# A change to a kernel

A Trainium2 kernel in Tile. Each change is traced through the code before it is run; then its result is given, and at the end why.

## The inputs

From the reference program:

~~~python
D_MODEL = 1024
BATCH = 1
SEQ = 256
DEPTH = 2
DN_ALPHA = (2.0 * DEPTH) ** 0.25
DN_BETA = (8.0 * DEPTH) ** -0.25
LN_EPS = 1e-5
NEG_INF = -1e30
D_FF = 256 * ((8 * D_MODEL // 3 + 255) // 256)
MACARON_WEIGHT = 0.5
CONV_CH = D_MODEL
CONV_WIDTH = 31
SSM_D_INNER = D_MODEL
SSM_HEAD_DIM = 64
SSM_HEADS = SSM_D_INNER // SSM_HEAD_DIM
SSM_GROUPS = 4
SSM_HEADS_PER_GROUP = SSM_HEADS // SSM_GROUPS
SSM_STATE = 128
SSM_CONV_WIDTH = 4
SSM_CHUNK = 256
SSM_CONV_DIM = SSM_D_INNER + 2 * SSM_GROUPS * SSM_STATE
NSA_HEAD_DIM = 64
NSA_HEADS = D_MODEL // NSA_HEAD_DIM
NSA_KV_HEADS = 4
NSA_GQA = NSA_HEADS // NSA_KV_HEADS
CMP_LEN = 32
CMP_STRIDE = 16
CMP_HIDDEN = 2 * NSA_HEAD_DIM
SEL_BLOCK = 64
N_SELECT = 16
WINDOW = 512
Q_BLOCK = 64
FORCED_SCORE = 1e4
ROPE_THETA = 10000.0
N_BRANCH = 3
A_IN = 2 * CONV_CH
B_IN = 2 * SSM_D_INNER + 2 * SSM_GROUPS * SSM_STATE + SSM_HEADS
C_IN = NSA_HEADS * NSA_HEAD_DIM + 6 * NSA_KV_HEADS * NSA_HEAD_DIM + 3 * NSA_HEADS
~~~

The reference program's inputs, by name, type and shape:

~~~text
x: float32 [1, 256, 1024]
c: float32 [1, 1024]
ada_w: float32 [2, 1024, 9216]
ada_b: float32 [2, 9216]
ln_g: float32 [2, 3, 1024]
ln_b: float32 [2, 3, 1024]
ffn_w_gate: float32 [2, 2, 1024, 2816]
ffn_w_up: float32 [2, 2, 1024, 2816]
ffn_w_down: float32 [2, 2, 2816, 1024]
w_in: float32 [2, 1024, 10816]
conv_a_w: float32 [2, 31, 1024]
conv_a_b: float32 [2, 1024]
norm_a_g: float32 [2, 1024]
norm_a_b: float32 [2, 1024]
w_a_out: float32 [2, 1024, 1024]
ssm_conv_w: float32 [2, 4, 2048]
ssm_conv_b: float32 [2, 2048]
ssm_dt_bias: float32 [2, 16]
ssm_a_log: float32 [2, 16]
ssm_d: float32 [2, 16]
ssm_norm_w: float32 [2, 1024]
w_b_out: float32 [2, 1024, 1024]
cmp_pe_k: float32 [2, 32, 64]
cmp_pe_v: float32 [2, 32, 64]
cmp_k_w1: float32 [2, 2048, 128]
cmp_k_w2: float32 [2, 128, 64]
cmp_v_w1: float32 [2, 2048, 128]
cmp_v_w2: float32 [2, 128, 64]
w_c_out: float32 [2, 1024, 1024]
w_o: float32 [2, 1024, 1024]
~~~

## The kernel

This version passes the check below. Parts that the changes do not touch are left out, as marked.

~~~python
from contextlib import ExitStack, contextmanager
import re
import numpy as np
import concourse.bass as bass
import concourse.tile as tile
from concourse import mybir
from concourse._compat import with_exitstack
F32 = mybir.dt.float32
F32R = mybir.dt.float32r
BF16 = mybir.dt.bfloat16
AF = mybir.ActivationFunctionType
ALU = mybir.AluOpType
AX = mybir.AxisListType
PSUM = bass.MemoryType.PSUM
P = 128
T = 256
D = 1024
KT = D // P
L = 2
# ... lines 20 to 27 left out
UNIT = 8
SPLIT = 8
GELU_C = 0.7978845608028654
VEC = {}
NVEC = 0
for _n, _w in (("ln_g", 24), ("ln_b", 24), ("conv_a_b", 8), ("norm_a_g", 8), ("norm_a_b", 8),
               ("conv_a_w", 8 * TAPS), ("ssm_conv_w", 16 * STAPS), ("ssm_conv_b", 16), ("ssm_norm_w", 8),
               ("ssm_d", 8), ("dt_bias", 1), ("a_log", 1), ("pe_k", 16), ("pe_v", 16), ("k_w2", 128), ("v_w2", 64)):
    VEC[_n] = (NVEC, _w)
# ... lines 37 to 43 stand in the diff
CSB = {}
NCSB = 0
for _n, _w in (("ident", 128), ("up", 128), ("lo", 384), ("cmp", 256)):
    CSB[_n] = (NCSB, _w)
    NCSB += _w
SETS = {}
for _i, _s in enumerate(((AF.Exp, AF.Tanh), (AF.Silu,), (AF.Sqrt,))):
# ... lines 51 to 56 left out
WAIT = 0.6
# ... lines 58 to 60 left out
    shape = tuple(shape)
    if shape not in _grids:
# ... lines 63 to 66 left out
def regroup(g, pattern, sizes):
    left, right = [re.findall(r"\([^)]*\)|\S+", side) for side in pattern.split("->")]
# ... lines 69 to 78 left out
class Buf:
    def __init__(self, pool, tag, shape, dt, name, psum):
        self.pool, self.tag, self.shape, self.dt, self.name, self.psum = pool, tag, tuple(shape), dt, name, psum
# ... lines 82 to 84 left out
        self.end = 0.0
# ... lines 86 to 90 left out
class View:
# ... lines 92 to 103 left out
    def rearrange(self, pattern, **sizes):
        return self._next(lambda a: a.rearrange(pattern, **sizes), regroup(self.g, pattern, sizes))
    def to_broadcast(self, shape):
        return self._next(lambda a: a.to_broadcast(shape), np.broadcast_to(self.g, shape))
    def bitcast(self, dt):
        return self._next(lambda a: a.bitcast(dt), self.g, dt)
    def window(self, offset, dims):
        shape = [self.shape[0]] + [n for _, n in dims]
        last = offset + sum(s * (n - 1) for s, n in dims)
# ... lines 113 to 134 left out
class Op:
    __slots__ = ("eng", "key", "cost", "fn", "seq", "deps", "users", "wait", "ready", "start", "end", "bufs", "table", "main", "lab")
class Plan:
# ... lines 138 to 141 left out
    def buf(self, pool, tag, shape, dt, name, kind=None, psum=False):
# ... lines 143 to 145 left out
    def rec(self, eng, cost, fn, outs, ins, key, table=None, extra=()):
        o = Op()
        o.eng, o.key, o.cost, o.fn, o.seq, o.table = eng, key, cost, fn, len(self.ops), table
# ... lines 149 to 181 left out
        o.ready = 0.0
# ... lines 183 to 187 left out
    def schedule(self, fifo, caps, kinds):
# ... lines 189 to 206 left out
        while len(out) < len(self.ops):
            best = None
            for e, (t, avail) in engines.items():
# ... lines 210 to 237 left out
                elif pick and e in ("ACT", "DVE"):
                    end = min(pick[0] + WAIT, pick[0] + pick[3].cost)
# ... lines 240 to 250 left out
            s, _, _, o = best
# ... lines 252 to 266 left out
            o.start, o.end = s, s + cost
            eng[0] = o.end
            if o.main:
                pos = max(pos, o.key)
            if o.eng == "DMA":
                o.end += 1.1
            out.append(o)
            for b in o.bufs:
                b.left -= 1
                b.end = max(b.end, o.end + LAT[o.eng])
                if not b.left and b.tag in caps:
                    free[b.tag].append(b.end)
                    if b.kind in kinds:
                        used[b.kind] -= 1
            for u, lat in o.users:
                u.wait -= 1
                u.ready = max(u.ready, o.end + lat)
                if not u.wait:
                    engines[u.eng][1].append(u)
        self.time = max(e[0] for e in engines.values())
        return out
RUSH = 20000
LEAD = 64
CONV = 670
# ... lines 291 to 300 stand in the diff
    TMP = 12
    RAW = 6
    WHI = 4
    WLO = 4
    def __init__(self, ctx, tc, a):
        super().__init__()
# ... lines 307 to 309 left out
        self.pools = {
            "one": pool("one", 1), "raw": pool("raw", self.RAW), "whi": pool("whi", self.WHI), "wlo": pool("wlo", self.WLO),
# ... lines 312 to 315 left out
        self.tile_no = 0
# ... lines 317 to 320 left out
        self.last = []
# ... lines 322 to 325 left out
    def key(self):
        return self.tile_no if self.keyed is None else self.keyed
# ... lines 328 to 332 left out
    def one(self, shape, name, dt=F32, tag=None):
        tag = tag or name
        self.slots[tag] = 1
        return self.buf(self.pools["one"], tag, shape, dt, name)
    def two(self, shape, name, dt=F32):
        self.slots[name] = 2
        return self.buf(self.pools["m2"], name, shape, dt, name)
    def some(self, shape, name, n):
        self.slots[name] = n
        return self.buf(self.pools[f"m{n}"], name, shape, F32, name)
    def big8(self, name, dt=F32, shape=(P, KT, T)):
        return self.buf(self.pools["b8"], "b8", shape, dt, name)
    def mm_bank(self, name="mm"):
        return self.buf(self.pools["mm"], "mm", (P, 512), F32, name, psum=True)
    def x_bank(self, name="x", kind="misc"):
        return self.buf(self.pools["x"], "x", (P, 512), F32, name, kind=kind, psum=True)
    def t256(self, name, dt=F32):
        return self.buf(self.pools["t"], "t", (P, T), dt, name)
# ... lines 351 to 353 left out
    def c(self, name):
        o, w = CST[name]
        return self.cst[:, o:o + w]
# ... lines 357 to 359 left out
    def op(self, eng, cost, fn, outs, ins, key=None, table=None, extra=()):
        return self.rec(eng, cost, fn, outs, ins, self.key() if key is None else key, table, extra)
    def mm(self, out, lhsT, rhs, start, stop, key=None):
        m, n = lhsT.n, rhs.n
        if lhsT.dt == F32:
            cost = max(n, 128 if m > 64 else 64) * 1.667e-3 + 0.005
        elif lhsT.dt == F32R:
            cost = max(n, 256 if m > 64 else 128) / 2400 + 0.0025
        else:
            cost = max(n, 64) / 2400 + 0.0025
        return self.op("PE", cost, lambda: self.nc.tensor.matmul(real(out), lhsT=real(lhsT), rhs=real(rhs),
                                                          start=start, stop=stop), [out], [lhsT, rhs], key)
    def trans(self, out, in_, ident, key=None):
# ... lines 373 to 375 left out
        return sum(0.06 for s in scalars if isinstance(s, View))
    def tt(self, out, a, b, op, key=None):
        self.op("DVE", 0.068 + 1.0417e-3 * out.n,
                lambda: self.nc.vector.tensor_tensor(real(out), real(a), real(b), op), [out], [a, b], key)
    def ts(self, out, a, s1, s2, op0, op1=None, key=None):
        rate = 1.03e-3 if a.buf.psum else 0.523e-3
        def fn():
            if s2 is None:
                self.nc.vector.tensor_scalar(real(out), real(a), real(s1), None, op0)
            else:
                self.nc.vector.tensor_scalar(real(out), real(a), real(s1), real(s2), op0, op1)
        self.op("DVE", 0.068 + rate * out.n + self.ap_cost(s1, s2), fn, [out], [a, s1, s2], key)
    def stt(self, out, a, s, b, op0, op1, key=None, accum_out=None):
# ... lines 389 to 394 left out
    def red(self, out, a, op, key=None):
        self.op("DVE", 0.068 + 1.03e-3 * a.n, lambda: self.nc.vector.tensor_reduce(real(out), real(a), AX.X, op),
                [out], [a], key)
    def recip(self, out, a, key=None):
        self.op("DVE", 0.068 + 6.25e-3 * out.n, lambda: self.nc.vector.reciprocal(real(out), real(a)), [out], [a], key)
    def cp(self, out, a, key=None):
        self.op("DVE", 0.068 + (1.03e-3 if a.buf.psum else 0.523e-3) * out.n,
                lambda: self.nc.vector.tensor_copy(real(out), real(a)), [out], [a], key)
    def act(self, out, a, f, key=None, scale=None, bias=None, accum_out=None, extra=()):
        def fn():
            k = {n: real(x) for n, x in (("scale", scale), ("bias", bias), ("accum_out", accum_out)) if x is not None}
            self.nc.scalar.activation(real(out), real(a), f, **k)
        cost = (0.05 if a.buf.psum else 0.093) + 0.8333e-3 * out.n
        cost += sum(0.093 for x in (scale, bias, accum_out) if isinstance(x, View))
        self.op("ACT", cost, fn, [out, accum_out], [a, scale, bias], key, SETS.get(f), extra)
    def zero(self, out, key=None):
        self.op("POOL", 0.04 + 0.83e-3 * out.n, lambda: self.nc.gpsimd.memset(real(out), 0.0), [out], [], key)
    def fill(self, out, x):
        self.op("DVE", 0.1, lambda: self.nc.vector.memset(real(out), x), [out], [])
    def dma(self, out, src, nbytes, key=None):
# ... lines 415 to 417 left out
    def unit(self, u, native):
        raw = self.buf(self.pools["raw"], "raw", (P, UNIT * P), F32, "raw")
        base = u * UNIT
        src = self.a["ws"][u]
# ... lines 422 to 447 left out
    def triple(self, out, wh, wl, xh, xl, start, stop, key, moving=False):
# ... lines 449 to 461 left out
    def main(self, o):
        o.main = True
        self.last.append(o)
    def pair(self, out, wh, wl, xh, start, moving=False):
# ... lines 466 to 471 left out
        self.main(self.op("PE", 2 * (n / 2400 + 0.0025), fn, [out], [wh, wl, xh], self.tile_no - 1))
    def single(self, out, wh, xl, stop, moving=False):
# ... lines 474 to 478 left out
        self.main(self.op("PE", n / 2400 + 0.0025, fn, [out], [wh, xl], self.tile_no - 1))
    def mm3(self, out, xh, xl, n):
        for k in range(n):
            i = self.tile_no
# ... lines 483 to 489 left out
    def setup(self):
        nc = self.nc
        cb = self.big8("cb", shape=(P, D))
        self.dma(cb, bass.AP(tensor=self.a["c"].tensor, offset=self.a["c"].offset, ap=[[0, P], [1, D]]), P * D * 4, -999)
        self.sc = self.one((P, D), "sc")
        self.act(self.sc, cb, AF.Silu)
        self.adab = self.one((P, L, 72), "adab")
# ... lines 497 to 502 stand in the diff
        for l in range(L):
            self.modbuf[l] = self.one((P, 72), f"modraw{l}")
            self.mod[l] = self.one((P, 72), f"mod{l}")
    def setup_late(self):
        self.cst = self.one((P, NCST), "cst")
        self.dma(self.cst, self.a["cst"], P * NCST * 4, 200)
        self.csb = self.one((P, NCSB), "csb", BF16)
        self.dma(self.csb, self.a["csb"], P * NCSB * 2, 200)
        self.oh = self.one((P, 16), "oh", F32R)
        self.act(self.oh, self.c("onehot"), AF.Copy, key=300)
    def ada_raw(self, l, i, key):
        raw = self.big8("ada", shape=(P, 2, D))
        self.dma(raw, self.a["ada"][l, i], P * 2 * D * 4, key)
        return raw
    def ada(self, l, t0, key, t1=None, raw=None):
        t1 = t0 + 1 if t1 is None else t1
        raw = raw or self.ada_raw(l, t0 // 2, key - 30)
        for j, t in enumerate((t0, t1)):
            s = slice(t, t + 1)
            self.stt(raw[:, j], raw[:, j], 1.0, self.sc, ALU.mult, ALU.mult, key=key, accum_out=self.modbuf[l][:, s])
            self.tt(self.mod[l][:, s], self.modbuf[l][:, s], self.adab[:, l, s], ALU.add, key=key)
    def modcol(self, l, sub, which):
        o = sub * 24 + which * 8
        return self.mod[l][:, o:o + 8]
    def prep_in(self, l, sub, g, b):
        new = lambda n: self.one((P, 8), n, tag=f"{n}{sub % 2}")
        A, B, ag, ab = new("A"), new("B"), new("ag"), new("ab")
        self.ts(A, self.modcol(l, sub, 1), 1.0, None, ALU.add)
        self.tt(B, A, b, ALU.mult)
        self.tt(B, B, self.modcol(l, sub, 0), ALU.add)
        self.tt(A, A, g, ALU.mult)
        self.ts(ag, g, ALPHA, None, ALU.mult)
        self.ts(ab, b, ALPHA, None, ALU.mult)
        return A, B, ag, ab
    def u_alloc(self):
        self.uh = self.big8("uh", F32R)
        self.ul = self.big8("ul", F32R)
        self.ha = self.big8("ha")
    def u_tile(self, k, xk, A, B):
        u = self.t256("u")
        self.act(self.uh[:, k], xk, AF.Identity, bias=B, scale=A)
        self.act(u, xk, AF.Identity, bias=B, scale=A)
        self.tt(self.ul[:, k], u, self.uh[:, k], ALU.subtract)
    def rstd(self, var, tag="rs"):
        sd = self.t256("sd")
        self.act(sd, var, AF.Sqrt, bias=self.eps)
        rs = self.one((P, T), tag)
        self.recip(rs, sd)
        return rs
    def res_begin(self, l, sub):
        self.r = self.big8("r")
        self.end = l == L - 1 and sub == 2
        if not self.end:
            self.prep_next(l, sub)
            self.p = self.big8("p", shape=(P, KT, T + 2))
            self.ts(self.p[:, :, T], self.A, -1.0, None, ALU.mult)
            self.cp(self.p[:, :, T + 1], self.B)
        if self.end:
            self.st = self.x_bank("st", None)
        self.mb = self.x_bank("mb", None)
        self.vb = self.x_bank("vb", None)
    def res_add(self, d, y, gc):
        if not self.end:
            return self.res_part(d, y, gc)
        r = self.r
        add = lambda o, a, b: self.tt(o, a, b, ALU.add)
        def square(k):
            sq = self.t256("sq")
            self.act(sq, r[:, k], AF.Square)
            return sq
        with self.at(self.tile_no - RUSH if d == KT - 1 else None):
            if d > 3:
                self.tt(self.ha[:, d], self.ha[:, d], self.shift, ALU.subtract, key=self.tile_no - 30)
            self.stt(r[:, d], y, gc[:, d:d + 1], self.ha[:, d], ALU.mult, ALU.add)
            if d == 1:
                self.sum = self.t256("sum")
                add(self.sum, r[:, 0], r[:, 1])
            elif d == 2:
                add(self.sum, self.sum, r[:, 2])
            elif d == 3:
                add(self.sum, self.sum, r[:, 3])
                self.mm(self.st[:, :T], self.ones, self.sum, True, True)
                self.shift = self.one((P, T), "shift")
                self.ts(self.shift, self.st[:, :T], 2.0, None, ALU.mult)
                for k in range(4):
                    self.tt(r[:, k], r[:, k], self.shift, ALU.subtract)
                sq = [square(k) for k in range(4)]
                add(sq[0], sq[0], sq[1])
                add(sq[2], sq[2], sq[3])
                add(sq[0], sq[0], sq[2])
                self.mm(self.vb[:, :T], self.ones, sq[0], True, False)
            elif d == 4:
                self.sq = square(d)
            elif 4 < d < KT - 1:
                sq = square(d)
                add(self.sq, self.sq, sq)
                if d == 5:
                    self.sum = self.t256("sum")
                    add(self.sum, r[:, 4], r[:, 5])
                else:
                    add(self.sum, self.sum, r[:, 6])
                    self.mm(self.mb[:, :T], self.ones, self.sum, True, False)
                    self.mm(self.vb[:, :T], self.ones, self.sq, False, False)
            elif d == KT - 1:
                sq = square(d)
                self.mm(self.mb[:, :T], self.ones, r[:, d], False, True)
# ... lines 609 to 644 stand in the diff
            with self.at(base + CHAIN[2] + CHAIN[3] * k):
                self.tt(r[:, k], r[:, k], self.rs, ALU.mult)
# ... lines 647 to 653 stand in the diff
            for b in banks:
                i = self.tile_no
                self.main(self.mm(b, self.wt(native=True), self.p[:, k], k == 0, k == KT - 1, key=i))
        return [self.fix(b) for b in banks]
    def fix(self, b):
        col = self.some((P, 2), "col", 8)
        self.cp(col, b[:, T:])
        t = self.t256("fix")
        self.stt(t, self.mean, col[:, 0:1], b[:, :T], ALU.mult, ALU.add)
        self.tt(t, t, self.rs, ALU.mult)
        return t, col[:, 1:2]
    def res_end(self, l, sub):
        if not self.end:
            return self.norm()
        r, mean = self.r, self.mb[:, :T]
        g = self.v("ln_g")[:, sub * 8:sub * 8 + 8]
        b = self.v("ln_b")[:, sub * 8:sub * 8 + 8]
        with self.at(self.tile_no - RUSH):
            self.act(self.warm, self.eps, AF.Sqrt, extra=[self.last[-4]])
            v = self.t256("v")
            self.act(v, mean, AF.Square)
            self.tt(v, self.vb[:, :T], v, ALU.subtract)
            rs = self.rstd(v)
        for k in range(KT):
            s = slice(k, k + 1)
            with self.at(self.tile_no - RUSH + 1 + k):
                self.tt(r[:, k], r[:, k], mean, ALU.subtract)
                self.tt(r[:, k], r[:, k], rs, ALU.mult)
                self.act(r[:, k], r[:, k], AF.Identity, bias=b[:, s], scale=g[:, s])
                self.dma(self.a["out"][:, k], r[:, k], P * T * 4)
    def prep_next(self, l, sub):
        if l == L - 1 and sub == 2:
            return
        g = self.v("ln_g")[:, sub * 8:sub * 8 + 8]
        b = self.v("ln_b")[:, sub * 8:sub * 8 + 8]
        nl, ns = (l, sub + 1) if sub < 2 else (l + 1, 0)
        self.A, self.B, self.ag, self.ab = self.prep_in(nl, ns, g, b)
    def hidden(self, f, g, u, gb=None, ub=None):
        sg = self.t256("sg")
        self.act(sg, g, AF.Silu, bias=gb)
        h = self.t256("h")
# ... lines 695 to 705 left out
    def ffn_up(self, nf, ready=None):
# ... lines 707 to 720 left out
        for k in range(KT):
# ... lines 722 to 727 left out
            if k == KT - 3:
                self.act(self.warm, self.eps, AF.Silu, extra=[self.last[-1]], key=self.tile_no - RUSH)
# ... lines 730 to 733 left out
    def ffn(self, l, sub, ada, ready=None):
        base = self.tile_no
        ada = list(ada)
        first = ADA0 if ready else ADA
        step = (2 * NF * KT + 4 * NF + 24 - first) / max(len(ada), 1)
        ada = [(base + first + i * step, x) for i, x in enumerate(ada)]
        def side():
            while ada and ada[0][0] - 30 <= self.tile_no:
                k, (al, t) = ada.pop(0)
                self.ada(al, t, k)
        nf = FIRST[2 * l + sub // 2]
        self.ffn_up(nf, ready)
        side()
        for f in range(nf, NF):
            m = self.mm_bank()
            self.proj(m[:, :T])
            self.proj(m[:, T:])
            self.hidden(f, m[:, :T], m[:, T:])
            side()
        gc = self.one((P, 8), "gc")
        for d in range(KT):
            m = self.mm_bank()
            self.mm3(m[:, :T], lambda f: self.hh[f // 8][:, f % 8], lambda f: self.hl[f // 8][:, f % 8], NF)
            if d == 0:
                self.res_begin(l, sub)
                self.ts(gc, self.modcol(l, sub, 2), 0.5, None, ALU.mult)
            self.res_add(d, m[:, :T], gc)
            side()
        while ada:
            k, (al, t) = ada.pop(0)
            self.ada(al, t, k)
        self.res_end(l, sub)
    def mixer(self, l, ada=()):
        z = self.early(4)
        self.mix_v()
        self.mix_small()
        self.mix_a(z)
        self.mix_c(l)
        self.gates("g2")
        self.mix_x()
# ... lines 774 to 786 stand in the diff
        self.V = self.one((P, 2, 512), "V")
        b = [self.x_bank(f"v{i}", None) for i in range(2)]
        late = []
        for k in range(KT):
            wh, wl = self.wt(4)
            for t in range(2):
# ... lines 793 to 800 left out
        for t in range(2):
            self.act(self.V[:, t], b[t], AF.Copy)
    def mix_small(self):
        one = self.one
        m = self.mm_bank()
        self.proj(m[:, :T])
        sm = self.t256("sm")
        self.act(sm, m[:, :T], AF.Identity, bias=self.v("dt_bias"))
        na = one((P, 1), "na")[0:16]
        self.act(na, self.v("a_log")[0:16], AF.Exp)
        self.ts(na, na, -1.0, None, ALU.mult)
        tb = self.x_bank("smt")
        for t in range(2):
            self.trans(tb[:, t * P:t * P + P], sm[:, t * P:t * P + P], self.c("ident"))
        tv = tb[:, :T].rearrange("p (t c) -> p t c", t=2)
        self.smt = smt = one((P, 2, 80), "smt")
        gate, dt, x = smt[:, :, 0:48], smt[:, :, 64:80], tv[:, :, 64:80]
        self.act(gate, tv[:, :, 0:48], AF.Tanh, scale=0.5)
        new = lambda n: one((P, 32), n).rearrange("p (t c) -> p t c", t=2)
        e, s_, p = new("spe"), new("sps"), new("spp")
        self.act(e, x, AF.Abs)
        self.act(e, e, AF.Exp, scale=-1.0)
        self.ts(dt, x, 0.0, None, ALU.max)
        self.ts(gate, gate, 0.5, 0.5, ALU.mult, ALU.add)
        self.ts(s_, e, 2.0, None, ALU.add)
# ... lines 826 to 828 left out
        self.ts(p, e, 1.0 / 15, None, ALU.mult)
# ... lines 830 to 833 left out
        self.gcm = one((P, 2, 16), "gcm")
        self.cp(self.gcm, gate.rearrange("p t (h b) -> p t h b", b=3)[:, :, :, 0])
        self.ts(self.gcm[:, 0], self.gcm[:, 0], self.c("late"), None, ALU.mult)
        with self.at(self.tile_no + 60):
            tri = self.c("tri")
            ab = self.x_bank("acs")
            self.mm(ab[0:16, :T], smt[:, 0, 64:80], tri, True, False)
            self.mm(ab[0:16, P:T], smt[:, 1, 64:80], tri[:, :P], False, True)
            acs = self.t256("acs")[0:16]
            self.ts(acs, ab[0:16, :T], na, None, ALU.mult)
            self.acr = acr = one((P, 384), "acr", F32R)
            self.zero(acr.bitcast(F32))
            for o, i in ((slice(0, T), slice(0, T)), (slice(T, 384), slice(P, T))):
                self.act(acr[0:16, o], acs[:, i], AF.Copy)
                self.tt(acr[32:48, o], acs[:, i], acr[0:16, o], ALU.subtract)
            nb = self.x_bank("nac")
            for t in range(2):
# ... lines 851 to 870 stand in the diff
        self.zero(S[64:, :1024].rearrange("p (g t) -> p g t", g=4)[:, :, T - 1:T])
        Sg = S[:, :1024].rearrange("p (i g t) -> p i g t", i=2, g=2)
        mv = m.rearrange("p (i t) -> p i t", i=2)
        for g in range(2):
            r = slice(g * 64, g * 64 + 64)
            self.act(Sg[0:64, :, g, :], mv[r], AF.Copy)
            self.cp(Sg[64:, :, g, 0:T - 1], mv[r, :, 1:])
        X = self.big8("X", shape=(P, 64, 16))
        pe = self.v("pe_v" if which else "pe_k")[:, None, :].to_broadcast([P, 64, 16])
        self.tt(X, S.window(0, [(16, 64), (2, 16)]), pe, ALU.add)
        return X
    def compress(self, X, w1):
        hb = self.x_bank("hid")
        for j in range(16):
            self.several(0.25, [(hb[w * 64:w * 64 + 64, :P], X[w][:, :, j], w1[w][:, j], j == 0, j == 15)
                                for w in range(2)])
        h = self.t256("gh")[:, :P]
        self.act(h, hb[:, :P], AF.Copy)
        t = self.t256("gt")[:, :P]
        self.tt(t, h, h, ALU.mult)
        self.ts(t, t, 0.044715, 1.0, ALU.mult, ALU.add)
        self.tt(t, t, h, ALU.mult)
        self.act(t, t, AF.Tanh, scale=GELU_C)
        self.stt(h, t, 1.0, h, ALU.add, ALU.mult)
        tb = self.x_bank("gT")
        self.trans(tb[:, :P], h, self.c("ident"))
        at = self.one((P, P), "at")
        self.ts(at, tb[:, :P], 0.5, None, ALU.mult)
# ... lines 899 to 905 stand in the diff
            for par in range(2):
                r = slice(par * 64, par * 64 + 64)
                dst = self.kcz[r, hf].window(16 * par, [(320, 2), (160, 2), (1, 16)])
                src = krc[r, 32 * hf:32 * hf + 32].rearrange("p (g n) -> p g n", g=2)[:, :, None, :]
                self.cp(dst, src.to_broadcast([64, 2, 2, 16]))
        self.vz = []
        for hf in range(2):
            ex = self.t256("ex")[:, :P]
            self.cp(ex.rearrange("p (g r n) -> p g r n", g=2, r=4),
                    at[:, 64 + 32 * hf:96 + 32 * hf].rearrange("p (g n) -> p g n", g=2)[:, :, None, :]
                    .to_broadcast([P, 2, 4, 16]))
            vb = self.x_bank("vcmp")
            self.mm(vb[:, :64], ex, self.v("v_w2"), True, True)
            vz = self.one((P, 8, 64), f"vz{hf}")
            self.tt(vz, vb[:, None, :64].to_broadcast([P, 8, 64]),
                    self.c("bmask")[:, :, None].to_broadcast([P, 8, 64]), ALU.mult)
            self.vz.append(vz)
    def mix_c(self, l):
        w1 = []
        for w in range(2):
            t = self.big8("w1", shape=(P, 16, P))
            self.dma(t, self.a["w1"][l, w], P * 16 * P * 4, key=self.tile_no - 30)
            w1.append(t)
        X = []
        for w in range(2):
            m = self.mm_bank("kc")
            self.proj(m[:, :T])
            self.proj(m[:, T:])
            X.append(self.windows(m, w))
        self.compress(X, w1)
        self.kd = self.big8("kd", shape=(P, 2, 2, 512))
        for kind in range(2):
            m = self.mm_bank("kk")
# ... lines 939 to 947 stand in the diff
        for i in range(0, KT, 2):
# ... lines 949 to 956 stand in the diff
        self.pct = []
        with self.at(pos):
            for hf in range(2):
                self.pct.append(self.attend_cmp(hf))
        steps = [(2 * i + e, t) for i in range(HEADS // 2) for t in range(2) for e in range(2)]
        self.pts = [None, None]
        span = self.tile_no - 16 - pos
        for i, (h, t) in enumerate(steps):
            with self.at(pos + 4 + i * span / len(steps)):
                self.attend_step(h, t)
    def attend_cmp(self, hf):
        two = self.two
        ident = self.c("ident")
        sb = self.x_bank("cs")
        for j in range(4):
            self.mm(sb[:, :T], self.kcz[:, hf, j * P:j * P + P], self.q[:, 4 * hf + j], j == 0, False)
        self.mm(sb[:, :T], self.cb("ident"), self.cb("cmp"), False, True)
        st = self.t256("st")
        self.act(st, sb[:, :T], AF.Copy)
        tb = self.x_bank("ct")
        for t in range(2):
            self.trans(tb[:, t * P:t * P + P], st[:, t * P:t * P + P], ident)
# ... lines 979 to 981 left out
        e = self.t256("ce")
        ev = e.rearrange("p (a n) -> p a n", n=16)
        self.tt(ev, tv, mx[:, :, None].to_broadcast([P, 16, 16]), ALU.subtract)
        self.act(e, e, AF.Exp, scale=0.125)
# ... lines 986 to 990 left out
        self.tt(ev, ev, sm[:, :, None].to_broadcast([P, 16, 16]), ALU.mult)
        pb = self.x_bank("cp")
        for t in range(2):
            self.trans(pb[:, t * P:t * P + P], e[:, t * P:t * P + P], ident)
        pct = self.one((P, T), f"pct{hf}")
        self.act(pct, pb[:, :T], AF.Copy)
        return pct
    def attend_step(self, h, t):
        two = self.two
        gates = self.smt[:, :, 0:48].rearrange("p t (h b) -> p t h b", b=3)
        idb, up, ident = self.cb("ident"), self.cb("up"), self.c("ident")
        g = h // 4
        rows = slice(h % 2 * 64, h % 2 * 64 + 64)
        kd = self.kd[rows, h // 8, (g + h) % 2]
# ... lines 1005 to 1028 left out
        pt = self.some((P, 512), "pt", 3)
# ... lines 1030 to 1045 left out
        if t:
            i = h // 2
            if 0 in NATIVE:
                self.oh_, self.ol_ = self.q, None
                self.act(self.q[:, i], self.ob[:, :T], AF.Copy)
                return
            if i == 0:
                self.oh_, self.ol_ = self.big8("oh", F32R), self.big8("ol", F32R)
            self.act(self.oh_[:, i], self.ob[:, :T], AF.Copy)
            self.tt(self.ol_[:, i], self.ob[:, :T], self.oh_[:, i], ALU.subtract)
    def mix_a(self, z):
        one = self.one
        self.ca = ca = self.big8("ca")
        cw = self.v("conv_a_w").rearrange("p (a b) -> p a b", b=TAPS)
        cbias = one((P, 8), "cbias")
        self.ts(cbias, self.v("conv_a_b"), 2.0, None, ALU.mult)
        end = self.tile_no + CONV
        for i in range(KT):
            ap = one((P, TAPS - 1 + T), f"ap{i}")
            self.zero(ap[:, :TAPS - 1])
            if i < 2:
                (y, yb), (g, gb) = z[2 * i:2 * i + 2]
                self.ts(gb, gb, 0.5, None, ALU.mult)
                self.ts(y, y, yb, None, ALU.add)
# ... lines 1070 to 1074 left out
            th = self.t256("th")
            self.act(th, g, AF.Tanh, scale=0.5, bias=gb)
            self.stt(ap[:, TAPS - 1:], th, 1.0, y, ALU.add, ALU.mult)
            k0 = self.tile_no
            lo = k0 + 8
            lo = self.convk = max(lo, getattr(self, "convk", 0)) if i else lo
            hi = lo + (end - lo) / (KT - i)
            self.convk = hi
            acc = [ca[:, i], self.t256("acc2")]
            self.act(acc[0], ap[:, :T], AF.Identity, bias=cbias[:, i:i + 1], scale=cw[:, i, 0:1], key=lo)
            self.act(acc[1], ap[:, 1:1 + T], AF.Copy, scale=cw[:, i, 1:2], key=lo)
            for j in range(2, TAPS):
                a = acc[j % 2]
                self.stt(a, ap[:, j:j + T], cw[:, i, j:j + 1], a, ALU.mult, ALU.add,
                         key=lo + (hi - lo) * j / TAPS)
            self.tt(acc[0], acc[0], acc[1], ALU.add, key=hi)
            self.act(acc[0], acc[0], AF.Copy, scale=0.5, key=hi)
    def conv_end(self):
        r = self.ca
# ... lines 1094 to 1112 stand in the diff
        for k in range(KT):
            x = r[:, k]
            t = self.t256("th")
            with self.at(pos - TAIL[3] + TAIL[4] * k):
                self.tt(x, x, rs, ALU.mult)
                self.act(x, x, AF.Identity, bias=gb[:, 8 + k:9 + k], scale=gb[:, k:k + 1])
# ... lines 1119 to 1123 left out
                self.act(hi[:, k], x, AF.Copy)
                self.tt(lo[:, k], x, hi[:, k], ALU.subtract)
        return hi, lo
    def mix_x(self):
        one = self.one
        sw = one((P, 16, STAPS), "sw")
        self.ts(sw.rearrange("p a b -> p (a b)"), self.v("ssm_conv_w"), 0.5, None, ALU.mult)
        sb = one((P, 16), "sbias")
        self.ts(sb, self.v("ssm_conv_b"), 0.5, None, ALU.mult)
        self.xs = self.big8("xs")
        self.xdt = self.big8("xdt", shape=(P, 2, D))
        bc = self.big8("bc")
        self.cbt = [None] * 4
        for i in range(16):
# ... lines 1138 to 1143 left out
            self.act(xp[:, STAPS - 1:], m[:, i % 2 * T:i % 2 * T + T], AF.Copy)
            acc = self.t256("acc")
            self.act(acc, xp[:, :T], AF.Identity, bias=sb[:, i:i + 1], scale=sw[:, i, 0:1])
            for j in range(1, STAPS):
                self.stt(acc, xp[:, j:j + T], sw[:, i, j:j + 1], acc, ALU.mult, ALU.add)
            th = self.t256("th")
            self.act(th, acc, AF.Tanh)
            o = self.xs[:, i] if i < 8 else bc[:, i - 8]
            self.stt(o, th, 1.0, acc, ALU.add, ALU.mult)
            if i < 8:
                tb = self.x_bank("xt")
                for t in range(2):
                    self.trans(tb[:, t * P:t * P + P], o[:, t * P:t * P + P], self.c("ident"))
# ... lines 1157 to 1160 left out
            elif i >= 12:
# ... lines 1162 to 1165 left out
                t = one((P, 384), f"cbt{g}")
                self.act(t, cb[:, :384], AF.Copy)
                self.cbt[g] = t
    def mix_z(self):
        self.zs = self.big8("zs")
        for i in range(0, KT, 2):
# ... lines 1172 to 1174 left out
            for j in range(2):
                zz = self.t256("zz")
                self.act(zz, m[:, j * T:j * T + T], AF.Copy, scale=0.5)
                th = self.t256("th")
                self.act(th, zz, AF.Tanh)
                self.stt(self.zs[:, i + j], th, 1.0, zz, ALU.add, ALU.mult)
    def ssd(self):
        ms = self.x_bank("ms", "tb")
        nw = self.v("ssm_norm_w")
        lo = self.cb("lo")
        idb = self.cb("ident")
        span = self.tile_no - 16 - self.ssd0
        exs = [None, None]
        for h in range(HEADS):
            with self.at(self.ssd0 + h * span / HEADS):
                i = h // 2
                eb = self.x_bank("eb", "sb")
                self.mm(eb[:, :384], self.oh[:, h:h + 1].to_broadcast([P, P]), self.acr, True, False)
                self.mm(eb[:, :P], idb, lo[:, :P], False, False)
                self.mm(eb[:, T:384], idb, lo[:, :P], False, True)
                ex = self.some((P, 512), "pt", 3)[:, :384]
                self.act(ex[:, :T], eb[:, :T], AF.Exp, bias=self.nac[:, h:h + 1])
                self.act(ex[:, T:], eb[:, T:384], AF.Exp, bias=self.nac[:, 16 + h:17 + h])
# ... lines 1198 to 1201 left out
                yb = self.x_bank("yb", "ob")
                rows = [slice(0, 64), slice(64, P)]
                col = lambda e: slice((h - 1 + e) * 64, (h + e) * 64)
                self.several(0.76, [(yb[rows[e], :T], self.xdt[:, 0, col(e)], exs[e][:, :T], True, False)
                                    for e in range(2)] +
                             [(yb[rows[e], P:T], self.xdt[:, 1, col(e)], exs[e][:, T:], False, True) for e in range(2)])
# ... lines 1208 to 1217 stand in the diff
            return self.xs, None, rs
        hi = self.big8("ybh", F32R)
        low = self.big8("ybl", F32R)
        for i in range(KT):
            x = self.xs[:, i]
            self.act(hi[:, i], x, AF.Copy, scale=nw[:, i:i + 1])
            self.stt(low[:, i], x, nw[:, i:i + 1], hi[:, i], ALU.mult, ALU.subtract)
        return hi, low, rs
    def gates(self, name):
        g = self.big8(name)
        setattr(self, name, g)
        for i in range(0, KT, 2):
# ... lines 1230 to 1232 left out
            self.act(g[:, i:i + 2], m.rearrange("p (a b) -> p a b", a=2), AF.Tanh, scale=0.5)
    def merge(self, step, yh, yl, rs=None, th=None):
        gates = getattr(self, th)
        if step == 0:
            self.mg = self.big8("mg")
        if step == 2:
            self.mgh, self.mgl = self.mg, None
            if 3 not in NATIVE:
                self.mgh = self.big8("mgh", F32R)
                self.mgl = self.big8("mgl", F32R)
        for d in range(0, KT, 2):
# ... lines 1244 to 1246 left out
            for j in range(2):
# ... lines 1248 to 1254 left out
                if rs is not None:
                    self.tt(t, t, rs, ALU.mult)
                self.tt(g, g, t, ALU.add)
                if step == 2 and 3 in NATIVE:
                    self.act(g, g, AF.Copy, scale=0.5)
                elif step == 2:
                    self.act(self.mgh[:, d + j], g, AF.Copy, scale=0.5)
                    self.stt(self.mgl[:, d + j], g, 0.5, self.mgh[:, d + j], ALU.mult, ALU.subtract)
# ... lines 1263 to 1270 left out
    def start(self):
        self.setup()
        self.x = self.big8("x")
        A = self.one((P, 8), "A", tag="A0")
        self.u_alloc()
        raws = []
        def raw(k):
            n = 2 * FIRST[0] * k - LEAD - FRONT
            raws.append(self.ada_raw(0, k, n))
            self.dma(self.x[:, k], self.a["x"][:, k], P * T * 4, n + 1)
        for k in range(NRAW):
            raw(k)
        def ready(k):
            if k + NRAW < KT:
                raw(k + NRAW)
            self.ada(0, 8 + k, -100 + k, k, raws[k])
            self.ts(A[:, k:k + 1], self.mod[0][:, 8 + k:9 + k], 1.0, None, ALU.add, key=-100 + k)
            with self.at(-100 + k):
                self.u_tile(k, self.x[:, k], A[:, k:k + 1], self.mod[0][:, k:k + 1])
            if k == KT - 1:
                for d in range(KT):
                    self.act(self.ha[:, d], self.x[:, d], AF.Copy, scale=ALPHA, key=200)
        return ready
    def load_vec(self, l):
        self.vec = self.one((P, NVEC), "vec")
        self.dma(self.vec, self.a["vec"][l], P * NVEC * 4, self.tile_no + 100)
    def run(self):
# ... lines 1298 to 1306 stand in the diff
        self.mixer(1)
        self.ffn(1, 2, pairs(1, 64, 72))
@with_exitstack
def tile_net(ctx: ExitStack, tc: tile.TileContext, aps):
    net = Net(ctx, tc, aps)
    net.run()
    net.emit()
def _consts():
    c = {}
# ... lines 1316 to 1324 stand in the diff
    sgn = np.where(i % 64 < 32, -1.0, 1.0)[:, None]
    for pos, a, b in ((np.arange(T), "cos", "sin"), (np.tile(np.arange(16) * 16 + 31, 4), "ccos", "csin")):
        ang = (pos.astype(f32)[None, :] * inv[i % 32][:, None]).astype(f32)
        c[a] = np.cos(ang.astype(np.float64))
        c[b] = np.sin(ang.astype(np.float64)) * sgn
    c["bmask"] = (i[:, None] // 16 == np.arange(8)[None, :])
# ... lines 1331 to 1334 left out
    b["ident"] = np.eye(P)
    up = np.where(i[None, :] > i[:, None], NEG, 0.0)
    z = np.zeros((P, P))
# ... lines 1338 to 1352 left out
def _pack(inp):
    inp = {k: np.asarray(v) for k, v in inp.items()}
    tiles, vecs, w1 = [], [], []
    for l in range(L):
        def ffn(i):
            g = _blocks(inp["ffn_w_gate"][l, i])
            u = _blocks(inp["ffn_w_up"][l, i])
            gu = np.stack([g, u], 1)
            n = FIRST[2 * l + i]
            tiles.append(gu[:n].reshape(2 * n, KT, P, P).transpose(1, 0, 2, 3).reshape(-1, P, P))
            tiles.append(gu[n:].reshape(-1, P, P))
            tiles.append(_blocks(inp["ffn_w_down"][l, i]).reshape(-1, P, P))
        ffn(0)
        w = inp["w_in"][l]
        aa = np.stack([_blocks(w[:, 0:1024]), _blocks(w[:, 1024:2048])], 1)
        tiles.append(aa[:2].reshape(4, KT, P, P).transpose(1, 0, 2, 3).reshape(-1, P, P))
# ... lines 1369 to 1410 left out
        vecs.append(np.concatenate([v[n] for n in VEC], 1))
        w1.append(np.stack([inp[n][l].reshape(16, P, P).transpose(1, 0, 2) for n in ("cmp_k_w1", "cmp_v_w1")]))
    ws = np.concatenate(tiles, 0)
    ws = ws.reshape(-1, UNIT, P, P).transpose(0, 2, 1, 3).reshape(-1, P, UNIT * P)
    ada = inp["ada_w"].transpose(0, 2, 1).reshape(L, 72, P, D)
    order = [t for k in range(8) for t in (8 + k, k)] + list(range(16, 72))
    ada = np.stack([ada[0][order]] + [ada[l] for l in range(1, L)])
    ada = ada.reshape(L, 36, 2, P, D).transpose(0, 1, 3, 2, 4)
# ... lines 1419 to 1444 left out
~~~

## The check

Each version is built for the chip and then run in the instruction-level simulator with its race detector on. The run must end, and the outputs must be finite and agree with the reference within bounds. A version can fail by a data race, a semaphore race, a deadlock, NaN or inf, wrong values, a read of memory that it has not written, or a refusal by the build. The simulator fills memory that was never written with NaN and refuses most reads of bytes that still belong to an earlier tile. Tile gives a tile its slot at its first write; tiles of one tag take their slots in the order in which the code first writes them, while other ready work may be reordered; a deadlock over slots is found when the kernel is built.

## Change 1, to the kernel above

~~~diff
--- before.py
+++ after.py
@@ -37,7 +37,7 @@
     NVEC += _w
 CST = {}
 NCST = 0
-for _n, _w in (("ident", 128), ("perm", 128), ("tri", 256), ("cos", 256), ("sin", 256), ("ccos", 64), ("csin", 64),
+for _n, _w in (("ident", 128), ("tri", 256), ("cos", 256), ("sin", 256), ("ccos", 64), ("csin", 64),
                ("bmask", 8), ("late", 1), ("onehot", 16)):
     CST[_n] = (NCST, _w)
     NCST += _w
@@ -291,10 +291,14 @@
 FIRST = (8, 2, 2, 2)
 CHAIN = (-8, 0, 16, 2)
 ADA = 80
+HA = 80
+SPLITA = 44
+STEP0 = 24
+COUNT = (3, 3, 2, 2, 0)
 NATIVE = (0,)
 TAIL = (60, 2, 44, 36, 4)
 FRONT = 6
-NRAW = 3
+NRAW = 2
 ADA0 = 150
 class Net(Plan):
     BIG = 10
@@ -497,6 +501,8 @@
         self.dma(self.adab, self.a["adab"], P * L * 72 * 4, -LEAD - 4)
         self.ones = self.one((P, P), "ones")
         self.fill(self.ones, 1.0 / D)
+        self.mean32 = self.one((P, P), "mean32")
+        self.fill(self.mean32, 1.0 / 32)
         self.eps = self.one((P, 1), "eps")
         self.fill(self.eps, EPS)
         self.warm = self.one((P, 1), "warm")
@@ -609,36 +615,27 @@
                 self.mm(self.vb[:, :T], self.ones, sq, False, True)
     def res_part(self, d, y, gc):
         r = self.r
-        add = lambda o, a, b: self.tt(o, a, b, ALU.add)
         with self.at(self.tile_no + CHAIN[0] if d == KT - 1 else None):
             self.stt(r[:, d], y, gc[:, d:d + 1], self.ha[:, d], ALU.mult, ALU.add)
             self.act(self.p[:, d, :T], r[:, d], AF.Copy, scale=self.A[:, d:d + 1])
-            if d == KT - 1:
-                self.mm(self.mb[:, :T], self.ones, r[:, d], False, True)
-            elif d in (1, 5):
-                self.sum = self.t256("sum")
-                add(self.sum, r[:, d - 1], r[:, d])
-            elif d in (2, 3, 6):
-                add(self.sum, self.sum, r[:, d])
-            if d in (3, 6):
-                self.mm(self.mb[:, :T], self.ones, self.sum, d == 3, False)
+            if d % 4 == 3:
+                self.partial(self.mb, [r[:, k] for k in range(d - 3, d + 1)], d > 3)
     def norm(self):
         base, r = self.tile_no, self.r
         with self.at(base + CHAIN[0]):
             self.act(self.warm, self.eps, AF.Sqrt, extra=[self.last[-4]])
             mean = self.mean = self.t256("mean")
-            self.act(mean, self.mb[:, :T], AF.Copy)
+            self.act(mean, self.combine(self.mb), AF.Copy)
         sq = {}
         for k in range(KT):
             with self.at(base + CHAIN[1] + k):
                 self.tt(r[:, k], r[:, k], mean, ALU.subtract)
                 sq[k] = self.t256("sq")
                 self.act(sq[k], r[:, k], AF.Square)
-                if k % 2:
-                    self.tt(sq[k], sq[k], sq[k - 1], ALU.add)
-                    self.mm(self.vb[:, :T], self.ones, sq[k], k == 1, k == KT - 1)
+                if k % 4 == 3:
+                    self.partial(self.vb, [sq[i] for i in range(k - 3, k + 1)], k > 3)
         with self.at(base + CHAIN[1] + KT):
-            self.rs = self.rstd(self.vb[:, :T])
+            self.rs = self.rstd(self.combine(self.vb))
             self.u_alloc()
         for k in range(KT):
             s = slice(k, k + 1)
@@ -647,7 +644,7 @@
                 self.u_tile(k, r[:, k], self.A[:, s], self.B[:, s])
         for k in range(KT):
             s = slice(k, k + 1)
-            self.act(self.ha[:, k], r[:, k], AF.Identity, bias=self.ab[:, s], scale=self.ag[:, s], key=base + 40)
+            self.act(self.ha[:, k], r[:, k], AF.Identity, bias=self.ab[:, s], scale=self.ag[:, s], key=base + HA)
     def early(self, n):
         banks = [self.x_bank(f"a{i}", None)[:, :T + 2] for i in range(n)]
         for k in range(KT):
@@ -774,13 +771,20 @@
         self.attend()
         self.merge(0, self.oh_, self.ol_, th="g2")
         self.ssd0 = self.tile_no
+        ada = list(ada)
+        def side(i):
+            for j in range(COUNT[i] if ada else 0):
+                self.ada(*ada.pop(0), self.tile_no + 8 + STEP0 * j)
+        side(0)
         self.mix_z()
+        side(1)
         self.gates("g1")
+        side(2)
         self.merge(1, *self.ssd(), th="g1")
+        side(3)
         self.gates("g0")
         y = self.conv_end()
-        for i, (al, t) in enumerate(ada):
-            self.ada(al, t, self.tile_no + 16 + 16 * i)
+        side(4)
         self.merge(2, *y, th="g0")
         self.mix_out(l)
     def mix_v(self):
@@ -851,20 +855,30 @@
                 self.trans(nb[:, t * 16:t * 16 + 16], acs[:, t * P:t * P + P], self.c("ident")[0:16, 0:16])
             self.nac = one((P, 32), "nac")
             self.ts(self.nac, nb[:, :32], -1.0, None, ALU.mult)
-    def rope(self, src, n, cos, sin, out):
-        xs = self.t256("xs")[:, :n]
-        self.act(xs, src, AF.Copy)
-        rot = self.x_bank("rot")
-        self.mm(rot[:, :n], self.c("perm"), xs, True, True)
-        t2 = self.t256("t2")[:, :n]
-        self.tt(t2, rot[:, :n], sin, ALU.mult)
-        self.tt(xs, xs, cos, ALU.mult)
-        self.tt(out, xs, t2, ALU.add)
+    def rope(self, src, cos, sin, out):
+        shape = src.shape
+        rot = self.some((P, 512), "pt", 3)[:, :src.n]
+        rot = rot if len(shape) < 3 else rot.rearrange("p (a b) -> p a b", a=shape[1])
+        for b in range(4):
+            self.act(rot[b * 32:b * 32 + 32], src[(b ^ 1) * 32:(b ^ 1) * 32 + 32], AF.Copy)
+        if len(shape) == 3:
+            cos, sin = (c[:, None, :].to_broadcast(shape) for c in (cos, sin))
+        self.tt(rot, rot, sin, ALU.mult)
+        self.tt(out, src, cos, ALU.mult)
+        self.tt(out, out, rot, ALU.add)
     def several(self, cost, calls):
         def fn():
             for out, lhsT, rhs, start, stop in calls:
                 self.nc.tensor.matmul(real(out), lhsT=real(lhsT), rhs=real(rhs), start=start, stop=stop)
         self.op("PE", cost, fn, [c[0] for c in calls], [x for c in calls for x in c[1:3]])
+    def partial(self, bank, tiles, last):
+        self.several(0.51, [(bank[g * 32:g * 32 + 32, T:], self.ones[:, :32], x, not last, last)
+                            for g, x in enumerate(tiles)])
+    def combine(self, bank):
+        t = self.t256("cmb")
+        self.act(t, bank[:, T:], AF.Copy)
+        self.mm(bank[:, :T], self.mean32, t, True, True)
+        return bank[:, :T]
     def windows(self, m, which):
         S = self.big8("S", shape=(P, 1040))
         self.zero(S[:, 1024:])
@@ -899,7 +913,7 @@
         kb = self.x_bank("kcmp")
         self.mm(kb[:, :64], self.v("k_w2"), at[:, :64], True, True)
         krc = self.t256("krc")[:, :64]
-        self.rope(kb[:, :64], 64, self.c("ccos"), self.c("csin"), krc)
+        self.rope(kb[:, :64], self.c("ccos"), self.c("csin"), krc)
         self.kcz = self.big8("kcz", shape=(P, 2, 512))
         self.zero(self.kcz)
         for hf in range(2):
@@ -939,9 +953,9 @@
             s = slice(kind * T, kind * T + T)
             for i in range(2):
                 self.proj(m[:, i * T:i * T + T])
+            self.rope(m.rearrange("p (a b) -> p a b", a=2), self.c("cos"), self.c("sin"), self.kd[:, :, 0, s])
             for i in range(2):
                 kd = self.kd[:, i]
-                self.rope(m[:, i * T:i * T + T], T, self.c("cos"), self.c("sin"), kd[:, 0, s])
                 self.act(kd[64:, 1, s], kd[0:64, 0, s], AF.Copy)
                 self.act(kd[0:64, 1, s], kd[64:, 0, s], AF.Copy)
         self.q = self.big8("q")
@@ -949,8 +963,7 @@
             m = self.mm_bank("q")
             for j in range(2):
                 self.proj(m[:, j * T:j * T + T])
-            for j in range(2):
-                self.rope(m[:, j * T:j * T + T], T, self.c("cos"), self.c("sin"), self.q[:, i + j])
+            self.rope(m.rearrange("p (a b) -> p a b", a=2), self.c("cos"), self.c("sin"), self.q[:, i:i + 2])
         self.attn0 = self.tile_no
     def attend(self):
         pos = self.attn0
@@ -1094,19 +1107,23 @@
         pos = self.tile_no
         with self.at(max(self.convk + 1, pos - TAIL[0] - 2)):
             st = self.x_bank("st")
-            self.several(3.44, [(st[:, :T], self.ones, r[:, d], d == 0, d == KT - 1) for d in range(KT)])
+            for d in (0, 4):
+                self.partial(st, [r[:, d + g] for g in range(4)], d > 0)
+            mean = self.combine(st)
             gb = self.one((P, 16), "gb")
             self.ts(gb[:, 0:8], self.v("norm_a_g"), 0.5, None, ALU.mult)
             self.ts(gb[:, 8:16], self.v("norm_a_b"), 0.5, None, ALU.mult)
         var = self.x_bank("var")
+        sq = []
         for e in range(KT):
             with self.at(pos - TAIL[0] + TAIL[1] * e):
-                self.tt(r[:, e], r[:, e], st[:, :T], ALU.subtract)
-                s = self.t256("sq")
-                self.act(s, r[:, e], AF.Square)
-                self.mm(var[:, :T], self.ones, s, e == 0, e == KT - 1)
+                self.tt(r[:, e], r[:, e], mean, ALU.subtract)
+                sq.append(self.t256("sq"))
+                self.act(sq[e], r[:, e], AF.Square)
+                if e % 4 == 3:
+                    self.partial(var, sq[e - 3:], e > 3)
         with self.at(pos - TAIL[2]):
-            rs = self.rstd(var[:, :T])
+            rs = self.rstd(self.combine(var))
         if 2 not in NATIVE:
             hi = self.big8("yah", F32R)
             lo = self.big8("yal", F32R)
@@ -1208,10 +1225,12 @@
                 x = self.xs[:, i]
                 self.stt(x, x, self.v("ssm_d")[:, i:i + 1], yb[:, :T], ALU.mult, ALU.add)
                 self.tt(x, x, self.zs[:, i], ALU.mult)
-                sq = self.t256("sq")
-                self.act(sq, x, AF.Square)
-                self.mm(ms[:, :T], self.ones, sq, i == 0, i == KT - 1)
-        rs = self.rstd(ms[:, :T], "shift")
+                if i % 4 == 3:
+                    sq = [self.t256("sq") for _ in range(4)]
+                    for g in range(4):
+                        self.act(sq[g], self.xs[:, i - 3 + g], AF.Square)
+                    self.partial(ms, sq, i > 3)
+        rs = self.rstd(self.combine(ms), "shift")
         if 1 in NATIVE:
             for i in range(KT):
                 self.act(self.xs[:, i], self.xs[:, i], AF.Copy, scale=nw[:, i:i + 1])
@@ -1298,9 +1317,9 @@
         ready = self.start()
         self.load_vec(0)
         pairs = lambda l, a, b: [(l, t) for t in range(a, b, 2)]
-        self.ffn(0, 0, pairs(0, 16, 56), ready)
+        self.ffn(0, 0, pairs(0, 16, SPLITA), ready)
         self.setup_late()
-        self.mixer(0, pairs(0, 56, 64))
+        self.mixer(0, pairs(0, SPLITA, 64))
         self.ffn(0, 2, pairs(0, 64, 72) + pairs(1, 0, 32))
         self.load_vec(1)
         self.ffn(1, 0, pairs(1, 32, 64))
@@ -1316,9 +1335,6 @@
     i = np.arange(P)
     f32 = np.float32
     c["ident"] = np.eye(P)
-    pm = np.zeros((P, P))
-    pm[(i // 64) * 64 + (i % 64 + 32) % 64, i] = 1
-    c["perm"] = pm
     tri = (i[:, None] <= i[None, :]).astype(f32)
     c["tri"] = np.concatenate([tri, np.ones((P, P))], 1)
     inv = (f32(10000.0) ** (-np.arange(32, dtype=f32) / f32(32))).astype(f32)
~~~

### Trace

1. The diff, in order.
 - The `perm` constant leaves `cst`. `HA`, `SPLITA = 44`, `STEP0` and `COUNT` are new, and `NRAW` goes from 3 to 2.
 - `mean32` (P×P, F32) is added and filled with 1/32.
 - `res_part` and `norm` sum through `partial` and `combine`, in banks `mb` and `vb`. The key for `ha` becomes `base + HA`.
 - `mixer` deals out `ada` at five `side(i)` points.
 - `rope` swaps blocks by ScalarE copies into a `pt` tile. `partial` and `combine` are defined. The callers in `compress` and `mix_c` change.
 - `conv_end` and `ssd` use `partial` on banks `st`, `var` and `ms`.
 - `run` splits the layer 0 modulation at 44 instead of 56. `_consts` loses `perm`.

2. Constants. `perm` took 128×4 = 512 bytes per partition and `mean32` takes 512, so space is level. The only reader of `self.c("perm")` was the old `rope`, which is replaced. `mean32` is filled in `setup`, before any `combine`.

3. `partial`. With g = 0..3 it writes `bank[g*32:g*32+32, T:]`, which is partitions 0, 32, 64 and 96 onward, columns 256 to 511, inside one 2 KiB bank. The start flag is `not last`. Does one start wipe another group's sum? The Trainium skill's page on PSUM says a first matmul clears the bank only on the quadrants it writes, and each g has its own quadrant. In `res_part`, d = 3 starts and d = 7 accumulates. `norm` does so at k = 3 and 7, `conv_end` at d = 0 and 4 and then e = 3 and 7, and `ssd` at i = 3 and 7. All have two calls, the first with start. Output starts at 0/32/64/96 are legal column tiles.

4. `combine`. Each quadrant row holds the sum over 128 partitions of x_g + x_(g+4), divided by 1024. The 128 rows are copied to SBUF and multiplied by 1/32: 32 equal rows per quadrant give the sum of four partials, which is the mean. Its start clears the whole bank's bits after both partial calls, and no later accumulation uses them. The matmul reads the SBUF copy `t`, so the order copy, matmul, read is carried by data. Closed.

5. Lifetimes. `sq[e - 3:]` at e = 3 is sq[0:4] and at e = 7 is sq[4:8], four tiles each time. The `t` pool has `TMP = 12`; four squares, `mean` and `cmb` fit in it. The lines of slot accounting are left out in part, and nothing printed shows a cycle.

6. `rope`. The old matrix sent row (i//64)*64 + (i%64+32)%64 to row i, so block 0 takes 1, 1 takes 0, 2 takes 3 and 3 takes 2. `b ^ 1` gives exactly that. Each copy is 32 partitions from a start of 0, 32, 64 or 96. `tt(out, src, cos)` has one PSUM input. For K, `self.kd[:, :, 0, s]` has shape (P, 2, 256), matching the regrouped bank; for q, `self.q[:, i:i + 2]` matches too. `rot` is written in all four blocks before its multiply. `pt` has 3 slots and is the same (P, 512) shape as in attention. Closed.

7. `NRAW = 2`. `raws` holds 0 and 1; `ready(0)` appends 2, and so on up to `ready(5)` with 7. `raws[k]` always exists.

8. `mixer`. `pairs(0, 44, 64)` has 10 entries and `COUNT` sums to 3+3+2+2+0 = 10. Gate columns 40 to 47 and columns 48 to 63 are recorded before `mix_out`. For `mixer(1)`, `ada` is empty and the count is 0. Closed.

9. `ffn(0, 0, pairs(0, 16, SPLITA), ready)`. The list has 14 entries, t = 16, 18, ..., 42. Which columns must exist at `res_begin(0, 0)`? `prep_next` takes nl = 0, ns = 1, and `prep_in` reads `modcol(0, 1, 1)`, o = 24 + 8 = 32, columns 32 to 39, and `modcol(0, 1, 0)`, columns 24 to 31. When is t = 38 recorded?

10. Numbers. D_FF = 256 × 11 = 2816, so NF = 22 blocks of 128. `first = ADA0 = 150`. step = (352 + 88 + 24 − 150)/14 = 314/14 = 22.43. `side()` records an entry once its key minus 30 is at most `tile_no`. One f uses two 8-tile projections, 16 tiles; the packed weights and `n = 2 * FIRST[0] * k` agree with one count per tile. After f = 21, `tile_no` is 352, the last `side()` before d = 0. The mm3 of d = 0 then runs, and `res_begin` comes before the next `side()`.
 - i = 0: 150 − 30 = 120, recorded.
 - i = 10 (t = 36): 374.3 − 30 = 344.3, recorded.
 - i = 11 (t = 38): 396.7 − 30 = 366.7, above 352, not recorded.
 So columns 38 and 39 have no writer yet when `prep_in` reads 32 to 39.

11. Does the old count have the same gap? It had 20 entries with step 15.7; i = 11 gave 322.7 − 30 = 292.7, recorded, and entries up to i = 14 (t = 44) were in. The gap comes from the larger step. Do the other calls have it? `ffn(0, 2, ...)` needs its entries 4 to 11: 80 + 11×19.2 = 291, in time. `ffn(1, 0, ...)` needs t up to 38, its first four entries, in time.

12. Could reordering save it? `rec` takes dependencies from recorded order. A write recorded after the read becomes a successor of that read, so the later `tt(self.mod[l][:, s], ...)` cannot come first. `start` wrote only columns 0 to 15, and this pass has reached 37. `mod0` has its own one-slot tag, so nothing else fills columns 38 and 39. `self.ts(A, self.modcol(l, sub, 1), 1.0, ...)` reads two columns of never-written SBUF.

13. Weighing. The new reductions and the rotary swap hold. The early read of `mod0` columns 38 and 39 is certain on every schedule, by a margin of about 15 tiles. The `proj` and `wt` bodies are left out, but the printed constants fix their count. The forecast is a read of unwritten memory.

Verdict before the run: it reads memory that it has not written, or goes out of bounds (chance of passing: 8 in 100).

### Result

The version read memory that it had not written, or went out of bounds.

~~~text
RuntimeError: Attempt to read data for sbuf tensor mod0_139 (id: 30) accessed memory that's partially uninitialized
~~~

## Trying a fix

Steps 9 to 12 found this fault: `mod0_139` in the message is `mod0`, and "partially uninitialized" fits columns 38 and 39 of the range 32 to 39. The repair must record i = 11 before `res_begin`; capping `step` does so and keeps `SPLITA` and `COUNT`.

~~~diff
--- before.py
+++ after.py
@@ -734,4 +734,5 @@
         first = ADA0 if ready else ADA
         step = (2 * NF * KT + 4 * NF + 24 - first) / max(len(ada), 1)
+        step = min(step, 16) if ready else step
         ada = [(base + first + i * step, x) for i, x in enumerate(ada)]
         def side():
~~~

Entry i = 11 now has key 150 + 176 = 326, due at 296, well before 352. The first pass nearly keeps the old spacing of 15.7, with 14 entries instead of 20, so pressure on the `b8` slots should not grow there. The other calls keep their steps and have their columns in time. What remains is a second fault behind this one: slots for the ten `ada` loads in `mixer`, or the squares held in `t`. Chance of passing: 77 in 100.

The patched version passed the check.

The pass confirms that writing columns 38 and 39 before `prep_in` cures the fault; the patched version was not run on a chip. "must record i = 11 before `res_begin`" is too strong: moving the `prep_next` read, with the lines that use `self.A`, behind a later `side()` would also give it a writer. The cap gives up spread: by the trace's tile count all 14 pairs are recorded by 352, none during the down blocks. `SPLITA` and `COUNT` stay.

## Why change 1 failed

The deciding rule comes from the code: a read gets its data only from writes recorded before it, and `side()` records by tile count, not by what `prep_next` will read. Before the change nothing but the denser spacing of a longer list protected this read.

On a chip, not run, `A` would take whatever bytes lay in columns 38 and 39 of `mod0` for its columns 6 and 7, and the result would be wrong unless those bytes happened to hold the right values.

The trace in hindsight. Steps 9 and 10 decided it and hold. Step 10's tile count rested on the left-out `proj` and `wt` bodies, and step 12 on left-out lines of `rec`; the message and the passing run support both. Step 5 left slot accounting open; the build got past it, since the simulator ran. The patched version keeps `partial`, `combine` and the new `rope`, which supports steps 3 to 6 in the simulator only.

To carry over. When a change alters the number, the spacing or the start of work items dealt out over a span, recompute the due time of each item that a fixed reader needs, and compare it with the last point at which items are recorded before that reader.
